# A change to a kernel

A Trainium2 kernel in raw Bass. Each change is traced through the code before it is run; then its result is given, and at the end why.

## The inputs

From the reference program:

~~~python
D_MODEL = 1024
BATCH = 1
SEQ = 128
DEPTH = 2
DEC_BATCH = 1
DEC_SEQ = 512
PAST_LEN = 128
GRID_W = 64
Q_BLOCK = 128
ROPE_THETA = 10000.0
DIFF_HEADS = 4
DIFF_HEAD_DIM = 64
DIFF_V_DIM = 2 * DIFF_HEAD_DIM
DIFF_QK_WIDTH = DIFF_HEADS * 2 * DIFF_HEAD_DIM
DIFF_WIDTH = DIFF_HEADS * DIFF_V_DIM
GQA_HEADS = 8
GQA_KV_HEADS = 2
GQA_HEAD_DIM = 64
GQA_GROUP = GQA_HEADS // GQA_KV_HEADS
GQA_WIDTH = GQA_HEADS * GQA_HEAD_DIM
GQA_KV_WIDTH = GQA_KV_HEADS * GQA_HEAD_DIM
FOURIER_GROUPS = 4
FOURIER_GROUP_DIM = 128
FOURIER_WIDTH = FOURIER_GROUPS * FOURIER_GROUP_DIM
N_BRANCH = 3
BRANCH_WIDTH = 512
IN_SIZES = (DIFF_QK_WIDTH, DIFF_QK_WIDTH, DIFF_WIDTH, GQA_WIDTH, GQA_KV_WIDTH, GQA_KV_WIDTH,
            FOURIER_WIDTH, N_BRANCH * D_MODEL)
IN_COLS = sum(IN_SIZES)
PEER_HEADS = 8
PEER_KEYS = 128
PEER_EXPERTS = PEER_KEYS * PEER_KEYS
PEER_QUERY_DIM = 128
PEER_HALF = PEER_QUERY_DIM // 2
PEER_TOPK = 16
PEER_CHUNK = 128
DEEPNORM_ALPHA = (2 * DEPTH) ** 0.25
def setup_inputs(seed: int = 0) -> dict:
    key = jax.random.key(seed)
    ks = jax.random.split(key, 24)
    def nrm(k, shape, scale):
        return jax.random.normal(k, shape, jnp.float32) * scale
    d = D_MODEL
    return {
        'x_prompt': nrm(ks[0], (BATCH, SEQ, d), 1.0),
        'x_sample': nrm(ks[1], (DEC_BATCH, DEC_SEQ, d), 1.0),
        'cache_diff_k': nrm(ks[2], (DEC_BATCH, DEPTH, PAST_LEN, DIFF_HEADS, 2 * DIFF_HEAD_DIM), 1.0),
        'cache_diff_v': nrm(ks[3], (DEC_BATCH, DEPTH, PAST_LEN, DIFF_HEADS, DIFF_V_DIM), 1.0),
        'cache_gqa_k': nrm(ks[4], (DEC_BATCH, DEPTH, PAST_LEN, GQA_KV_HEADS, GQA_HEAD_DIM), 1.0),
        'cache_gqa_v': nrm(ks[5], (DEC_BATCH, DEPTH, PAST_LEN, GQA_KV_HEADS, GQA_HEAD_DIM), 1.0),
        'c': nrm(ks[6], (DEC_BATCH, d), 1.0),
        'c_ctx': nrm(ks[7], (d,), 1.0),
        'w_mod': nrm(ks[8], (DEPTH, d, 6 * d), 0.5 * d ** -0.5),
        'b_mod': nrm(ks[9], (DEPTH, 6 * d), 0.01),
        'w_in': nrm(ks[10], (DEPTH, d, IN_COLS), d ** -0.5),
        'diff_lam': nrm(ks[11], (DEPTH, 4, DIFF_HEAD_DIM), 0.1),
        'diff_norm_g': 1.0 + nrm(ks[12], (DEPTH, DIFF_V_DIM), 0.01),
        'q_norm_g': 1.0 + nrm(ks[13], (DEPTH, GQA_HEAD_DIM), 0.01),
        'k_norm_g': 1.0 + nrm(ks[14], (DEPTH, GQA_HEAD_DIM), 0.01),
        'w_branch': nrm(ks[15], (DEPTH, N_BRANCH, BRANCH_WIDTH, d), DEEPNORM_BETA * BRANCH_WIDTH ** -0.5),
        'w_out': nrm(ks[16], (DEPTH, d, d), DEEPNORM_BETA * d ** -0.5),
        'ln_g': 1.0 + nrm(ks[17], (DEPTH, 2, d), 0.01),
        'ln_b': nrm(ks[18], (DEPTH, 2, d), 0.01),
        'peer_wq': nrm(ks[19], (DEPTH, d, PEER_HEADS * PEER_QUERY_DIM), d ** -0.5),
        'peer_subkeys': nrm(ks[20], (DEPTH, PEER_HEADS, 2, PEER_KEYS, PEER_HALF), PEER_HALF ** -0.5),
        'peer_u': nrm(ks[21], (DEPTH, PEER_EXPERTS, d), d ** -0.5),
        'peer_v': nrm(ks[22], (DEPTH, PEER_EXPERTS, d), DEEPNORM_BETA),
    }
def setup_inputs(seed=0):
    import zlib
    import numpy as np
    out = dict(_drawn_inputs(seed))
    spreads = {}
    factors = {'cache_diff_k': 7.599,
     'cache_diff_v': 7.265,
     'cache_gqa_k': 8.0,
     'cache_gqa_v': 8.0,
     'b_mod': 3.993,
     'diff_lam': 8.0,
     'diff_norm_g': 8.0,
     'q_norm_g': 8.0,
     'k_norm_g': 5.68}
    for name, (base, spread) in spreads.items():
        noise = np.random.default_rng([zlib.crc32(name.encode()), seed]).standard_normal(out[name].shape)
        drawn = base * np.exp(spread * noise) if base else spread * noise
        out[name] = __import__('jax').numpy.asarray(drawn.astype(out[name].dtype))
    for name, factor in factors.items():
        out[name] = (out[name] * factor).astype(out[name].dtype)
    return out
~~~

## The kernel

This version passes the check below. Parts that the changes do not touch are left out, as marked.

~~~python
from contextlib import ExitStack
import concourse.bass as bass
from concourse import mybir
from concourse.alu_op_type import AluOpType as ALU
F32 = mybir.dt.float32
F32R = mybir.dt.float32r
U32 = mybir.dt.uint32
ACT = mybir.ActivationFunctionType
AX = mybir.AxisListType
P = 128
D = 1024
KC = D // P
LAYERS = 2
NT = 5
T = NT * P
TH = T // 2
# ... lines 17 to 19 left out
ALPHA = float((2 * LAYERS) ** 0.25)
# ... lines 21 to 23 left out
RING = 4
SLOT = 2048
MOD1, GQ, KV, DQ, DK, DV, FZ, DFT, MOD2 = 0, 8, 10, 11, 13, 15, 17, 19, 21
MERGE, OUT, SUB, WQA, WQB, PEER = 37, 55, 59, 60, 64, 68
NB = KEYS // 2
PER_LAYER = PEER + 2 * NB
POSITION = [n % RING for n in range(WQA)] + [(n - WQA) % 3 for n in range(WQA, PEER)] \
    + [n % RING for n in range(PEER, PER_LAYER)]
FILLS = [POSITION.count(p) for p in range(RING)]
N_STD = 6
# ... lines 34 to 40 stand in the diff
UNITS = 8
N_UNIT = NT * UNITS
TURN_GROUPS = 12
# ... lines 44 to 53 left out
N_V = 10 * NB
PARAM_DMAS = 4
C_ID, C_IOTA, C_COS, C_SIN, C_NSIN, C_ROPEC, C_ROPES, C_ONE, C_LAM = 0, 128, 256, 384, 512, 640, 768, 896, 1024
# ... lines 57 to 63 stand in the diff
        def sem(name):
            return ctx.enter_context(nc.semaphore(name))
        slab_floats = 53200
        slab_at = -(-nc.sbuf_base // 32) * 32
        ctx.enter_context(nc.sbuf_tensor("slab", [P, slab_floats], F32))
        def at(name, shape, offset, dt=F32):
            size = 1
            for s in shape:
                size *= s
            assert offset + size <= slab_floats, (name, offset, size)
            t = nc.alloc_sbuf_tensor_at(name, [P] + list(shape), dt, offset=slab_at + 4 * offset)
            return t, offset + -(-size // 8) * 8
# ... lines 76 to 82 left out
        stats, o = at("stats", [NT, 2, 6], o)
        mv, o = at("mv", [NT, 2], o)
        var, o = at("var", [64], o)
        std, o = at("std", [64], o)
        rstd, o = at("rstd", [64], o)
# ... lines 88 to 91 left out
        rinv, o = at("rinv", [4, 2], o)
        rneg, o = at("rneg", [2], o)
        ring_at = o
# ... lines 95 to 105 stand in the diff
        q_at = o
        qT, o = at("qT", [8, T], o)
        k_at = o
        kT, o = at("kT", [5, 768], o)
        V, o = at("V", [6, 640], o)
        f_at = o
        fT, o = at("fT", [4, T], o)
        ck_at = o
        ckb, _ = at("ckb", [640], ck_at)
        qcur, o = at("qcur", [8, P], ck_at)
        tmp_at = o
        lamp, _ = at("lamp", [2, 64], tmp_at + 4096)
# ... lines 118 to 123 stand in the diff
        pT, t = at("pT", [2, 2, 5, P], t)
        o = t
        mhi, t = at("mhi", [2, SLOT], ck_at, F32R)
        assert t <= tmp_at + 3840
        sg, t = at("sg", [2, T], tmp_at + 3840 + 2 * D)
        mtmp, t = at("mtmp", [T], t)
        otmp, t = at("otmp", [2, 256], t)
        oall, _ = at("oall", [NT, D], z_at)
# ... lines 132 to 138 stand in the diff
        mT_hi, _ = at("mT_hi", [KC, T], q_at, F32R)
        gate1, _ = at("gate1", [2, D], tmp_at + 3840)
        mrow, _ = at("mrow", [1024], slab_floats - 1024)
        o = arena
        stg, o = at("stg", [2, NB, 2, 64], o)
        xn2, _ = at("xn2", [2, D], arena)
        qT2, o = at("qT2", [8, T], o)
        ohA, _ = at("ohA", [4, 4, P], o)
        work, o = at("work", [16, P], o)
        ohE, _ = at("ohE", [2, 4, P], o)
        ohB, _ = at("ohB", [2, 4, P], o + 1024)
        cand, o = at("cand", [8, 256], o)
        score, o = at("score", [16, P], o)
        qcur2, _ = at("qcur2", [8, P], ring_at + POSITION[SUB] * SLOT + 1024)
# ... lines 153 to 173 left out
        lnr2, _ = at("lnr2", [2, D], hi_at)
# ... lines 175 to 178 left out
        PS = ctx.enter_context(nc.psum_tensor("PS", [P, 8 * 512], F32))
        def bank(b, a=0, e=512):
            return PS[:, b * 512 + a:b * 512 + e]
        def two_banks(b, n):
            return PS[:, b * 512:(b + 2) * 512].rearrange("p (b n) -> p b n", b=2)[:, :, 0:n]
        slot_full = [sem(f"slot_full{i}") for i in range(RING)]
        setup = sem("setup")
# ... lines 186 to 198 left out
        row_ready = sem("row_ready")
        var_ready = sem("var_ready")
        std_ready = sem("std_ready")
        xn_ready = sem("xn_ready")
        xT_full = sem("xT_full")
        hT_ready = sem("hT_ready")
        z_full = sem("z_full")
# ... lines 206 to 223 left out
        o_full = sem("o_full")
        o_ready = sem("o_ready")
# ... lines 226 to 233 stand in the diff
        mT_lo_ready = sem("mT_lo_ready")
        mg_full = sem("mg_full")
# ... lines 236 to 238 left out
        out_done = sem("out_done")
# ... lines 240 to 265 left out
        layer_done = sem("layer_done")
        y_stored = sem("y_stored")
        block = ctx.enter_context(nc.Block())
        def wait_slot(eng, l, n, extra=0):
            p = POSITION[n]
            eng.wait_ge(slot_full[p], 16 * (l * FILLS[p] + POSITION[:n].count(p) + 1 + extra))
# ... lines 272 to 292 left out
        def _(sp):
            def load(l, n):
                sp.dma_start(ring[:, POSITION[n], :],
                             weights[bass.ds(l * PER_LAYER + n, 1)].rearrange("o p f -> (o p) f")
                             ).then_inc(slot_full[POSITION[n]], 16)
            with sp.Fori(0, LAYERS) as l:
# ... lines 299 to 309 left out
                with sp.Fori(0, NB // 2 - 2) as i:
                    for u in range(4):
# ... lines 312 to 316 left out
                        sp.dma_start(ring[:, (RING + 1 + u) % RING, :],
                                     weights[bass.ds(l * PER_LAYER + i * 4 + (PEER + RING + 1 + u), 1)]
                                     .rearrange("o p f -> (o p) f")
                                     ).then_inc(slot_full[(RING + 1 + u) % RING], 16)
# ... lines 321 to 327 left out
            sp.wait_ge(layer_done, LAYERS)
# ... lines 329 to 331 left out
        def _(pool):
            pool.dma_start(const[:, :], consts).then_inc(setup, 16)
            pool.dma_start(x[:, :, :], x_in.rearrange("t p d -> p t d")).then_inc(setup, 16)
            pool.dma_start(cnd[:, :, :], cond.rearrange("p (k s) -> p k s", s=2)).then_inc(setup, 16)
            with pool.Fori(0, LAYERS) as l:
                def one(ap):
                    return ap[bass.ds(l, 1)]
                pool.wait_ge(layer_free, l + 1)
                pool.dma_start(bc[:, :], one(bcol).rearrange("o p n -> (o p) n")).then_inc(params, 16)
# ... lines 341 to 346 stand in the diff
                pool.dma_start(one(new_dk).rearrange("o p n -> (o p) n"), z[:, 0, 0, :]).then_inc(kv_stored, 16)
                pool.dma_start(one(new_dv).rearrange("o p n -> (o p) n"), V[:, 0, 0:512]).then_inc(kv_stored, 16)
                pool.dma_start(one(new_gv).rearrange("o p n -> (o p) n"), V[:, 0, 512:640]).then_inc(kv_stored, 16)
# ... lines 350 to 355 stand in the diff
                        g = idxT[:, 2, bass.ds(i * 16 + 4 * u, 4)].unsqueeze(2).broadcast_to([P, 4, P])
                        nc.gpsimd.tensor_tensor(ohB[:, u % 2, :, :], ohE[:, u % 2, :, :], g, ALU.mult).then_inc(oh_ready, 1)
# ... lines 358 to 365 left out
                pool.wait_ge(setup, 48)
# ... lines 367 to 380 left out
            pool.wait_ge(kv_stored, 64 * LAYERS)
        @block.tensor
        def _(pe):
            mm = nc.tensor.matmul
            def group(out, pairs):
                for n, (a, b) in enumerate(pairs):
                    last = mm(out, a, b, start=(n == 0), stop=(n == len(pairs) - 1))
                return last
            def turn(out, in_):
                return nc.tensor.transpose(out, in_, ident)
            with pe.Fori(0, LAYERS) as l:
                def three(out, a_hi, a_lo, b_hi, b_lo, first, final):
                    mm(out, a_hi, b_hi, start=first, stop=False)
                    mm(out, a_hi, b_lo, start=False, stop=False)
                    return mm(out, a_lo, b_hi, start=False, stop=final)
                def modulation(slot, out, extra=0):
                    wait_slot(pe, l, slot, extra)
                    w = ring[:, slot % RING, :].rearrange("p (k n) -> p k n", k=KC)
                    group(out, [(cnds[:, c, :], w[:, c, :]) for c in range(KC)]).then_inc(mod_full, 1)
# ... lines 400 to 408 left out
                for n in range(2):
                    mod_columns(layer_at(l, N_COL, n + 1), bank(0, 16 * n, 16 * n + 16))
                def ln_turn(part, src):
                    for t in range(NT):
                        pe.wait_ge(xn_ready, layer_at(l, 10, 5 * part + t + 1))
                        for h in range(2):
                            j = 10 * part + 2 * t + h
                            if 2 * t + h >= 4:
                                pe.wait_ge(hT_ready, layer_at(l, N_HT, j - 3))
                            for c in range(4):
                                last = turn(bank(4 + j % 4, c * P, c * P + P), src[:, t % 2, (4 * h + c) * P:(4 * h + c + 1) * P])
                            last.then_inc(xT_full, 1)
# ... lines 421 to 434 stand in the diff
                    if j >= 2:
                        pe.wait_ge(tr_ready, layer_at(l, N_TR, j - 1))
                    for c, a in enumerate(ins):
                        last = turn(bank(4 + j % 2, c * P, c * P + P), a)
# ... lines 439 to 462 left out
                pe.wait_ge(z_ready, layer_at(l, N_Z, N_Z))
# ... lines 464 to 498 left out
                def attend(t, nk):
# ... lines 500 to 521 left out
                    def turn_probs(u, m):
# ... lines 523 to 526 left out
                        src = wd[:, u % 2, :] if u < 4 else prob[:, u % 2, m, :]
# ... lines 528 to 559 left out
                for w in range(2):
                    pe.wait_ge(diag_ready, layer_at(l, 2, w + 1))
                    for s in range(2):
                        for h in range(2):
                            last = mm(bank(4 * w + 2 * s + h), const[:, C_ONE:C_ONE + P], diag[:, w, s, 4 * h:4 * h + 4, :],
                                      start=True, stop=True)
                    last.then_inc(row_full, 1)
                pe.wait_ge(row_ready, layer_at(l, 2, 2))
                pe.wait_ge(dn_ready, l + 1)
                for t in range(NT):
                    for h in range(2):
                        j = 2 * t + h
                        if j >= 4:
                            pe.wait_ge(br_ready, layer_at(l, N_BR, j - 3))
                        for c in range(4):
# ... lines 575 to 581 stand in the diff
                        wb = ring[:, (slot + 1) % RING, :].rearrange("p (c n) -> p c n", c=4)
                        for dc in range(4):
                            j = 8 * n + 4 * half + dc
# ... lines 585 to 587 left out
                            wg_hi = mhi[:, g % 2, :].rearrange("p (c n) -> p c n", c=KC)
                            wg_lo = ring_lo[:, split_slot(g) % RING, :].rearrange("p (c n) -> p c n", c=KC)
# ... lines 590 to 593 left out
                            for th in range(2):
                                ts = slice(th * TH, th * TH + TH)
# ... lines 596 to 600 left out
                            for th in range(2):
                                ts = slice(th * TH, th * TH + TH)
                                src = [fT[:, c, ts] if n == 2 else brT[:, 4 * n + c, ts] for c in range(4)]
# ... lines 604 to 606 left out
                pe.wait_ge(mT_lo_ready, layer_at(l, KC, KC))
                for k in range(4):
                    pe.wait_ge(mlo_ready, layer_at(l, N_MSPLIT, 12 + k + 1))
                    w_hi = mhi[:, k % 2, :].rearrange("p (c n) -> p c n", c=KC)
                    w_lo = ring_lo[:, (OUT + k) % RING, :].rearrange("p (c n) -> p c n", c=KC)
                    for t in range(NT):
                        j = 5 * k + t
                        if j >= 4:
                            pe.wait_ge(out_done, layer_at(l, N_OUT, j - 3))
# ... lines 616 to 668 left out
                def up(b, s, wait_gelu=True):
                    uh = ring_hi[:, s, :].rearrange("p (c j n) -> p c j n", c=KC, j=2)
                    ul = ring_lo[:, s, :].rearrange("p (c j n) -> p c j n", c=KC, j=2)
                    for j in range(2):
                        if wait_gelu:
                            pe.wait_ge(gelu_ready, l * (2 * NB) + b * 2 + (j - 1))
                        for c in range(KC):
                            for th in range(2):
                                ts = slice(th * TH, th * TH + TH)
# ... lines 678 to 696 left out
                up(0, PEER % RING, wait_gelu=False)
# ... lines 698 to 721 left out
        def _(act):
            A = nc.scalar.activation
            act.wait_ge(setup, 48)
            A(cnds[:, :, :], cnd[:, :, :], ACT.Silu).then_inc(cond_ready, 1)
            used = lamw[:, 11:12]
            nc.scalar.copy(used, const[:, 0:1]).then_inc(tile_expanded, 1)
            with act.Fori(0, LAYERS) as l:
# ... lines 729 to 731 left out
                def modulate(part):
                    for t in range(NT):
                        s = 0 if t == 0 else 1
                        for h in range(2):
                            j = 10 * part + 2 * t + h
                            act.wait_ge(xT_full, layer_at(l, N_HT, j + 1))
                            for c in range(4):
                                k = 4 * h + c
                                q = 24 * part + k
# ... lines 741 to 746 stand in the diff
                        act.wait_ge(col_full, n)
                    nc.scalar.copy(mrow[0:2, :], src).then_inc(mrow_ready, 1)
                for n in range(2):
                    mod_rows(layer_at(l, N_MOD, 4 * n + 4), layer_at(l, N_COL, n) if n else None, PS[0:2, 1024 * n:1024 * n + 1024])
# ... lines 751 to 757 stand in the diff
                        j = 5 * k + t
                        act.wait_ge(z_full, layer_at(l, N_Z, j + 1))
                        src = bank(j % 4, 0, 256)
                        if k < 2:
                            dst = z[:, 0, t, :].rearrange("p (c v d) -> p c v d", c=4, v=2)[:, :, k, :]
                            last = nc.scalar.copy(dst, src.rearrange("p (c d) -> p c d", c=4))
                        elif k == 2:
                            nc.scalar.copy(zk[:, t, :], src[:, 0:P])
                            last = nc.scalar.copy(V[:, t, 512:640], src[:, P:256])
                        else:
                            n = (k - 3) // 2
                            cols = slice(256 * ((k - 3) % 2), 256 * ((k - 3) % 2) + 256)
# ... lines 770 to 775 stand in the diff
                    act.wait_ge(tr_full, layer_at(l, N_TR, j + 1))
                    src = bank(4 + j % 2, 0, n * P)
                    if dst.ndim == 3:
                        src = src.rearrange("p (c n) -> p c n", c=n)
                    nc.scalar.copy(dst, src).then_inc(tr_ready, 1)
# ... lines 781 to 804 left out
                def dft_out2(k):
                    act.wait_ge(f2_full, layer_at(l, N_F, k + 1))
                    src = bank(6 + k % 2)
                    if k == 0:
                        nc.scalar.copy(fT[:, :, 0:P], src.rearrange("p (g n) -> p g n", g=4)).then_inc(f2_ready, 1)
                    else:
                        nc.scalar.copy(fT[:, k - 1, P:T], src).then_inc(f2_ready, 1)
# ... lines 812 to 816 left out
                def attend(t, nk):
# ... lines 818 to 820 left out
                    cols = slice(0, P) if nk == 1 else bass.ds(t * P, P)
                    nc.scalar.copy(qcur[:, :, :], qT[:, :, cols]).then_inc(qcur_ready, 1)
# ... lines 823 to 831 left out
                    def probs_out(u, m):
# ... lines 833 to 836 left out
                        if nk == 1:
                            nc.scalar.copy(pT[:, u % 2, m, 0, :], four[:, 0:P]).then_inc(pT_ready, 1)
                        else:
                            nc.scalar.copy(pT[:, u % 2, m, 0:4, :].rearrange("p k n -> p (k n)"), four)
                            nc.scalar.copy(pT[:, u % 2, m, 4, :], fifth).then_inc(pT_ready, 1)
# ... lines 842 to 852 left out
                    attend(t, 5)
                for w, dst in enumerate((gate1, gate2)):
                    act.wait_ge(row_full, layer_at(l, 2, w + 1))
# ... lines 856 to 862 stand in the diff
                        act.wait_ge(br_full, layer_at(l, N_BR, j + 1))
                        nc.scalar.copy(brT[:, 4 * h:4 * h + 4, t * P:t * P + P],
                                       bank(j % 4).rearrange("p (c n) -> p c n", c=4)).then_inc(br_ready, 1)
                def slot_hi(g):
                    wait_slot(act, l, split_slot(g))
                    nc.scalar.copy(mhi[:, g % 2, :], ring[:, split_slot(g) % RING, :]).then_inc(mhi_ready, 1)
                def merged_hi(c):
                    act.wait_ge(mg_done, layer_at(l, N_MG, 16 + c + 1))
                    nc.scalar.copy(mT_hi[:, c, :], mT[:, c, :]).then_inc(mT_hi_ready, 1)
# ... lines 872 to 891 left out
                for j in range(4):
                    act.wait_ge(q_full, layer_at(l, N_Q, j + 1))
                    nc.scalar.copy(qT2[:, 2 * j:2 * j + 2, 0:P],
                                   bank(4 + j, 0, 256).rearrange("p (h n) -> p h n", h=2)).then_inc(q_ready, 1)
                act.drain()
                def query_tile(t):
                    cols = slice(t * P, t * P + P) if isinstance(t, int) else bass.ds(t * P, P)
                    nc.scalar.copy(qcur2[:, :, :], qT2[:, :, cols]).then_inc(qcur2_ready, 1)
                def copy_scores(t):
                    act.wait_ge(sc_full, l * NT + t + 1)
                    nc.scalar.copy(score[:, :, :].rearrange("p s n -> p (s n)"), PS[:, 0:2048]).then_inc(score_ready, 1)
                def expand_tile(t, first=False, final=False):
# ... lines 904 to 908 left out
                    nc.scalar.copy(idxT[:, :, :].rearrange("p a n -> p (a n)"), bank(4, 0, 3 * P)).then_inc(idxT_ready, 1)
                    if not final:
                        copy_scores(t + 1)
                    for half in range(2):
# ... lines 913 to 915 left out
                        with act.Fori(0, 4) as i:
                            for u in range(4):
                                act.wait_ge(quad_full, l * N_QUAD + t * QUADS + i * 4 + (16 * half + u + 1))
                                nc.scalar.copy(st[:, :, bass.ds(i * 16 + 4 * u, 4)],
                                               bank(4 + u).rearrange("p (t j) -> p j t", t=4)).then_inc(quad_ready, 1)
# ... lines 921 to 925 left out
                    nc.scalar.copy(used, const[:, 0:1]).then_inc(tile_expanded, 1)
# ... lines 927 to 929 left out
                for j in range(4, N_Q):
                    act.wait_ge(q_full, layer_at(l, N_Q, j + 1))
                    nc.scalar.copy(qT2[:, j - 4, P:T], bank(4 + j % 4)).then_inc(q_ready, 1)
# ... lines 933 to 939 left out
                nc.scalar.copy(hT_hi[:, :, :], hT[:, :, :]).then_inc(hhi_ready, 1)
                def split_hi(s, n):
                    act.wait_ge(slot_full[s], 16 * (l * FILLS[s] + n + (POSITION[:PEER].count(s) + 1)))
                    nc.scalar.copy(ring_hi[:, s, :], ring[:, s, :]).then_inc(hi_ready, 1)
# ... lines 944 to 967 left out
        def _(dve):
            tt, ts_, copy = nc.vector.tensor_tensor, nc.vector.tensor_scalar, nc.vector.tensor_copy
            stt = nc.vector.scalar_tensor_tensor
            reduce = nc.vector.tensor_reduce
            dve.wait_ge(setup, 48)
            nc.vector.memset(lamw[:, 10:11], 0.0).then_inc(ring_free, 1)
            copy(lamw[:, 8:10], const[:, 0:2]).then_inc(layer_free, 1)
# ... lines 975 to 991 stand in the diff
                    for t in range(NT):
                        if t >= 2:
# ... lines 994 to 1006 stand in the diff
                    tt(x[:, :, :], x[:, :, :], g, ALU.mult)
                    dve.drain()
                    last = tt(x[:, :, :], x[:, :, :], b, ALU.add)
                    return last
                dve.wait_ge(params, layer_at(l, 16 * PARAM_DMAS, 16 * PARAM_DMAS))
                lv = row[:, 0:256].rearrange("p (a b d) -> p a b d", a=2, b=2)
                tt(lamp[:, :, :], lv[:, :, 0, :], lv[:, :, 1, :], ALU.mult)
                dve.drain()
                reduce(lamw[:, 0:2], lamp[:, :, :], AX.X, ALU.add).then_inc(lam_sum, 1)
                dve.wait_ge(lam_exp, l + 1)
                tt(lamw[:, 4:5], lamw[:, 2:3], lamw[:, 3:4], ALU.subtract)
                copy(lamw[:, 6:7], const[:, bass.ds(l * 2 + (C_LAM + 1), 1)])
                dve.drain()
                tt(lamw[:, 4:5], lamw[:, 4:5], const[:, bass.ds(l * 2 + C_LAM, 1)], ALU.add)
                dve.drain()
                ts_(lamw[:, 5:6], lamw[:, 4:5], -1.0, None, ALU.mult)
                dve.wait_ge(col_full, layer_at(l, N_COL, 2))
                cols = PS[:, 0:64].rearrange("p (q s) -> p q s", s=2)
                tt(modc[:, 0:8, :], cols[:, 0:8, :], bc[:, 0:8].unsqueeze(2).broadcast_to([P, 8, 2]), ALU.add)
# ... lines 1026 to 1031 stand in the diff
                    c = ropec.unsqueeze(2).broadcast_to([P, 4, heads, 32])
                    s = ropes.unsqueeze(2).broadcast_to([P, 4, heads, 32])
                    r = [rot[:, n, 0:4 * heads * 32].rearrange("p (t h f) -> p t h f", t=4, h=heads) for n in range(4)]
                    tt(r[0], xe, c, ALU.mult)
                    tt(r[1], xo, s, ALU.mult)
                    tt(r[2], xe, s, ALU.mult)
                    tt(r[3], xo, c, ALU.mult)
                    dve.drain()
                    tt(xe, r[0], r[1], ALU.subtract)
                    return tt(xo, r[2], r[3], ALU.add)
                gq = z[:, 0, :, :].rearrange("p t (h d) -> p (t h) d", d=64)
                gk = zk[:, :, :].rearrange("p t (h d) -> p (t h) d", d=64)
                dve.wait_ge(z_ready, layer_at(l, N_Z, 15))
# ... lines 1045 to 1050 left out
                ts_(var[:, 0:50], var[:, 0:50], 1.0 / 64, EPS, ALU.mult, ALU.add).then_inc(var_ready, 1)
# ... lines 1052 to 1062 left out
                for buf, done in ((1, 25), (0, 35)):
                    dve.drain()
                    dve.wait_ge(z_ready, layer_at(l, N_Z, done))
# ... lines 1066 to 1068 left out
                def attend(t, nk):
# ... lines 1070 to 1073 left out
                    def maxima(u):
# ... lines 1075 to 1079 left out
                        ts_(nbias[:, u % 2, :], smx[:, u % 2, :], -SCALE, None, ALU.mult).then_inc(mx_ready, 1)
                    def weights_of(u):
# ... lines 1082 to 1094 left out
                        stt(wd[:, b, 0:w], prob[:, b, 0, 0:w], rinv[:, u % 4, 0:1], prob[:, b, 1, 0:w],
                            ALU.mult, ALU.add).then_inc(w_ready, 1)
# ... lines 1097 to 1127 left out
                ts_(modc[:, 32:40, :], modc[:, 32:40, :], 1.0, None, ALU.add).then_inc(mod_ready, 1)
# ... lines 1129 to 1132 left out
                reduce(var[:, 0:20], sq[:, :].rearrange("p (n d) -> p n d", d=P), AX.X, ALU.add)
                dve.drain()
                ts_(var[:, 0:20], var[:, 0:20], 1.0 / P, EPS, ALU.mult, ALU.add).then_inc(var_ready, 1)
                root_wait(2)
                nc.vector.reciprocal(rstd[:, 0:20], std[:, 0:20])
                dve.drain()
                ts_(rstd[:, 0:20], rstd[:, 0:20], lamw[:, 6:7], None, ALU.mult)
                dve.drain()
                tt(dv4, dv4, rstd[:, 0:20].rearrange("p (t h) -> p t h", t=NT).unsqueeze(3).broadcast_to([P, NT, 4, P]),
                   ALU.mult)
# ... lines 1143 to 1150 stand in the diff
                    tt(ring_lo[:, p, :], ring[:, p, :], mhi[:, g % 2, :].bitcast(F32), ALU.subtract).then_inc(mlo_ready, 1)
                def merged_lo(c):
                    dve.wait_ge(mT_hi_ready, layer_at(l, KC, c + 1))
                    tt(mT_lo[:, c, :], mT[:, c, :], mT_hi[:, c, :].bitcast(F32), ALU.subtract).then_inc(mT_lo_ready, 1)
                slot_lo(0)
                slot_lo(1)
                for j in range(N_MG):
# ... lines 1158 to 1163 left out
                    if n == 0:
                        tt(m, two_banks(b, TH), s, ALU.mult).then_inc(mg_done, 1)
                    else:
                        tt(tm, two_banks(b, TH), s, ALU.mult)
                        dve.drain()
                        tt(m, m, tm, ALU.add).then_inc(mg_done, 1)
                        dve.drain()
                    if j % 2:
                        slot_lo(j // 2 + 2)
                    if j >= 18:
# ... lines 1174 to 1179 stand in the diff
                    cols = slice(256 * k, 256 * k + 256)
# ... lines 1181 to 1192 stand in the diff
                with dve.Fori(0, NT) as t:
                    dve.wait_ge(score_ready, l * NT + t + 1)
# ... lines 1195 to 1229 left out
                    tt(pv[:, :, :], pv[:, :, :], pm[:, 8:16].unsqueeze(2).broadcast_to([P, 8, TOPK]),
                       ALU.subtract).then_inc(best_ready, 1)
# ... lines 1232 to 1252 left out
                    tt(idx[:, 2, :].rearrange("p (h k) -> p h k", h=8), pw[:, :, :],
                       pm[:, 8:16].unsqueeze(2).broadcast_to([P, 8, TOPK]), ALU.mult).then_inc(idx_ready, 1)
# ... lines 1255 to 1273 left out
                tt(hT_lo[:, :, :], hT[:, :, :], hT_hi[:, :, :].bitcast(F32), ALU.subtract).then_inc(hlo_ready, 1)
                def split_lo(s, n):
                    dve.wait_ge(hi_ready, l * N_SPLIT + n + 1)
                    tt(ring_lo[:, s, :], ring[:, s, :], ring_hi[:, s, :].bitcast(F32), ALU.subtract).then_inc(split_ready, 1)
                def weigh(b, j, u, gcount):
# ... lines 1279 to 1286 left out
                    tt(W_lo[:, u, j, :], wtmp[:, :], W_hi[:, u, j, :].bitcast(F32), ALU.subtract).then_inc(W_ready, 1)
                    dve.drain()
                def add_up(b, n0, n1, par):
                    for n in range(n0, n1):
# ... lines 1291 to 1293 left out
                        tt(a, a, bank(4 + (10 * par + n) % 4), ALU.add).then_inc(v_done, 1)
# ... lines 1295 to 1315 left out
                for t in range(NT):
                    tt(acc[:, t, :], acc[:, t, :], gate2[:, 0 if t == 0 else 1, :], ALU.mult)
                dve.drain()
                stt(x[:, :, :].rearrange("p t d -> p (t d)"), x[:, :, :].rearrange("p t d -> p (t d)"), ALPHA,
# ... lines 1320 to 1326 stand in the diff
    f = np.float64
    n = np.arange(P)
# ... lines 1329 to 1347 left out
def weight_stream(np, w_mod, w_in, w_branch, w_out, peer_wq, peer_subkeys, peer_u, peer_v, dft):
# ... lines 1349 to 1375 left out
    return out.reshape(LAYERS * PER_LAYER, P, SLOT)
def build(nc):
    def dram(name, shape, kind):
        return nc.dram_tensor(name, shape, F32, kind=kind).ap()
    ins = {n: dram(n, s, "ExternalInput") for n, s in (
        ("weights", (LAYERS * PER_LAYER, P, SLOT)), ("consts", (P, NCONST)), ("x_in", (NT, P, D)),
        ("cond", (P, 2 * KC)), ("bcol", (LAYERS, P, 48)), ("rows", (LAYERS, 512)),
        ("lnrows", (LAYERS * 2, 2, D)), ("cache_k", (LAYERS, P, 640)), ("cache_v", (LAYERS, P, 640)))}
    outs = {n: dram(n, s, "ExternalOutput") for n, s in (
# ... lines 1385 to 1391 stand in the diff
    rows = np.concatenate([i["diff_lam"].reshape(LAYERS, 256), i["q_norm_g"], i["k_norm_g"], i["diff_norm_g"]], 1)
    b = i["b_mod"]
    return {
        "weights": weight_stream(np, i["w_mod"], i["w_in"], i["w_branch"], i["w_out"], i["peer_wq"],
                                 i["peer_subkeys"], i["peer_u"], i["peer_v"], dft),
        "consts": table,
        "x_in": np.concatenate([i["x_prompt"].reshape(1, P, D), i["x_sample"].reshape(4, P, D)], 0),
        "cond": c(np.stack([i["c_ctx"], i["c"][0]], -1).reshape(KC, P, 2).transpose(1, 0, 2).reshape(P, 2 * KC)),
        "bcol": c(b.reshape(LAYERS, 48, P).transpose(0, 2, 1)),
        "rows": rows,
# ... lines 1402 to 1419 left out
~~~

## The check

Each version is built for the chip and then run in the instruction-level simulator with its race detector on. The run must end, and the outputs must be finite and agree with the reference within bounds. A version can fail by a data race, a semaphore race, a deadlock, NaN or inf, wrong values, a read of memory that it has not written, or a refusal by the build. The simulator fills memory that was never written with NaN and refuses most reads of bytes that still belong to an earlier tile.

## Change 1, to the kernel above

~~~diff
--- before.py
+++ after.py
@@ -34,7 +34,8 @@
 N_MOD = 24
 N_COL = 6
 N_HT = 20
-N_Z = 55
+N_IN = 11
+N_Z = 5 * N_IN
 N_BLK = 4
 N_TR = 18
 N_F = 5
@@ -57,7 +58,7 @@
 NCONST = 1028
 def layer_at(l, per_layer, n):
     return l * per_layer + n
-def trunk(nc, weights, consts, x_in, cond, bcol, rows, lnrows, cache_k, cache_v,
+def trunk(nc, weights, consts, x_in, cond, bcol, rows, lnrows, cache_k, cache_v, x_wait,
           y, new_dk, new_dv, new_gk, new_gv, gate_matrix):
     ctx = ExitStack()
     with ctx:
@@ -95,11 +96,13 @@
         ring, o = at("ring", [RING, SLOT], o)
         ht_at = o
         hT, o = at("hT", [KC, T], o)
+        x_at = o
         x, o = at("x", [NT, D], o)
         gate2, o = at("gate2", [2, D], o)
         arena = o
         ring_lo, _ = at("ring_lo", [RING, SLOT], ring_at, F32R)
         hT_lo, _ = at("hT_lo", [KC, T], ht_at, F32R)
+        h_hi, _ = at("h_hi", [KC, T], x_at, F32R)
         z_at = o
         z, o = at("z", [2, NT, 512], o)
         zk, o = at("zk", [NT, P], o)
@@ -118,6 +121,8 @@
         xn, _ = at("xn", [2, D], tmp_at)
         sq, _ = at("sq", [2560], tmp_at)
         rot, _ = at("rot", [4, 1024], tmp_at)
+        in_hi = [at("in_hi0", [SLOT], f_at, F32R)[0],
+                 at("in_hi1", [SLOT], tmp_at + 4224, F32R)[0]]
         acs, _ = at("acs", [2, 2, 512], tmp_at)
         prob, t = at("prob", [2, 2, 640], tmp_at)
         wd, t = at("wd", [2, 640], t)
@@ -132,7 +137,7 @@
         mT, _ = at("mT", [KC, T], z_at)
         brT, _ = at("brT", [8, T], q_at)
         diag, t = at("diag", [2, 2, KC, P], k_at)
-        h_hi, t = at("h_hi", [KC, T], k_at, F32R)
+        x_mix, t = at("x_mix", [NT, D], k_at)
         lnr, t = at("lnr", [2, D], t)
         assert t <= f_at
         mT_lo, _ = at("mT_lo", [KC, T], z_at, F32R)
@@ -226,8 +231,12 @@
         dn_ready = sem("dn_ready")
         br_full = sem("br_full")
         br_ready = sem("br_ready")
-        hm_hi = sem("hm_hi")
-        hm_lo = sem("hm_lo")
+        x_away = sem("x_away")
+        x_back = sem("x_back")
+        h_hi_ready = sem("h_hi_ready")
+        h_lo_ready = sem("h_lo_ready")
+        in_hi_ready = sem("in_hi_ready")
+        in_lo_ready = sem("in_lo_ready")
         mhi_ready = sem("mhi_ready")
         mlo_ready = sem("mlo_ready")
         mT_hi_ready = sem("mT_hi_ready")
@@ -341,6 +350,12 @@
                 pool.dma_start(row[:, :], one(rows).rearrange("o n -> (o n)").partition_broadcast(P)).then_inc(params, 16)
                 pool.dma_start(ckb[:, :], one(cache_k).rearrange("o p n -> (o p) n")).then_inc(params, 16)
                 pool.dma_start(V[:, 5, :], one(cache_v).rearrange("o p n -> (o p) n")).then_inc(params, 16)
+                pool.dma_start(one(x_wait).rearrange("o t p d -> p (o t) d"), x[:, :, :]).then_inc(x_away, 16)
+                for k in range(N_IN):
+                    p = POSITION[GQ + k]
+                    pool.wait_ge(in_hi_ready, layer_at(l, N_IN, k + 1))
+                    nc.gpsimd.tensor_tensor(ring_lo[:, p, :], ring[:, p, :], in_hi[k % 2][:, :].bitcast(F32),
+                                            ALU.subtract).then_inc(in_lo_ready, 1)
                 pool.wait_ge(blk_ready, layer_at(l, N_BLK, 2))
                 pool.dma_start(one(new_gk).rearrange("o p n -> (o p) n"), zk[:, 0, :]).then_inc(kv_stored, 16)
                 pool.wait_ge(z_ready, layer_at(l, N_Z, 5 * 9))
@@ -350,6 +365,9 @@
                 pool.wait_ge(o_ready, layer_at(l, N_UNIT, N_UNIT))
                 pool.dma_start(lnr[:, :, :], lnrows[bass.ds(l * 2, 1)].rearrange("o a n -> (o a n)")
                                .partition_broadcast(P)).then_inc(ln1_rows, 16)
+                pool.wait_ge(setup, 48)
+                pool.wait_ge(row_ready, layer_at(l, 2, 2))
+                pool.dma_start(x_mix[:, :, :], one(x_wait).rearrange("o t p d -> p (o t) d")).then_inc(x_back, 16)
                 with pool.Fori(0, NT) as t:
                     def gate_quad(i, u):
                         pool.wait_ge(eq_ready, l * N_QUAD + t * QUADS + i * 4 + (u + 1))
@@ -421,14 +439,19 @@
                 ln_turn(0, xn)
                 pe.wait_ge(hT_ready, layer_at(l, N_HT, 10))
                 def project(k):
-                    wait_slot(pe, l, GQ + k)
-                    w = ring[:, (GQ + k) % RING, :].rearrange("p (k n) -> p k n", k=KC)
+                    pe.wait_ge(in_lo_ready, layer_at(l, N_IN, k + 1))
+                    w_hi = in_hi[k % 2][:, :].rearrange("p (k n) -> p k n", k=KC)
+                    w_lo = ring_lo[:, POSITION[GQ + k], :].rearrange("p (k n) -> p k n", k=KC)
                     for t in range(NT):
                         j = 5 * k + t
+                        if k == 0:
+                            pe.wait_ge(h_lo_ready, layer_at(l, NT, t + 1))
                         if j >= 4:
                             pe.wait_ge(z_ready, layer_at(l, N_Z, j - 3))
-                        group(bank(j % 4, 0, 256), [(hT[:, c, t * P:t * P + P], w[:, c, :])
-                                                    for c in range(KC)]).then_inc(z_full, 1)
+                        for c in range(KC):
+                            last = three(bank(j % 4, 0, 256), h_hi[:, c, t * P:t * P + P], hT_lo[:, c, t * P:t * P + P],
+                                         w_hi[:, c, :], w_lo[:, c, :], c == 0, c == KC - 1)
+                        last.then_inc(z_full, 1)
                 tr = [0]
                 def qk_turn(ins):
                     j = tr[0]
@@ -575,7 +598,6 @@
                             last = turn(bank(j % 4, c * P, c * P + P), oall[:, t, (4 * h + c) * P:(4 * h + c + 1) * P])
                         last.then_inc(br_full, 1)
                 pe.wait_ge(br_ready, layer_at(l, N_BR, N_BR))
-                pe.wait_ge(hm_lo, l + 1)
                 for n in range(3):
                     for half in range(2):
                         slot = MERGE + 6 * n + 3 * half
@@ -741,6 +763,9 @@
                                 last = A(hT[:, k, t * P:t * P + P], bank(4 + j % 4, c * P, c * P + P), ACT.Identity,
                                          bias=modc[:, q, s:s + 1], scale=modc[:, q + 8, s:s + 1])
                             last.then_inc(hT_ready, 1)
+                        if part == 0:
+                            act.drain()
+                            nc.scalar.copy(h_hi[:, :, t * P:t * P + P], hT[:, :, t * P:t * P + P]).then_inc(h_hi_ready, 1)
                 def mod_rows(slots, n, src):
                     act.wait_ge(mod_full, slots)
                     if n is not None:
@@ -751,7 +776,15 @@
                 act.wait_ge(lam_sum, l + 1)
                 A(lamw[:, 2:4], lamw[:, 0:2], ACT.Exp).then_inc(lam_exp, 1)
                 root(0, NT)
+                def in_slot_hi(k):
+                    if k < N_IN:
+                        wait_slot(act, l, GQ + k)
+                        nc.scalar.copy(in_hi[k % 2][:, :], ring[:, POSITION[GQ + k], :]).then_inc(in_hi_ready, 1)
+                in_slot_hi(0)
+                in_slot_hi(1)
                 act.wait_ge(mod_ready, layer_at(l, 2, 1))
+                act.wait_ge(x_away, 16 * (l + 1))
+                act.wait_ge(xn_ready, layer_at(l, 10, NT))
                 modulate(0)
                 def project(k):
                     for t in range(NT):
@@ -770,6 +803,7 @@
                             dst = [z[:, 1, t, cols], z[:, 0, t, cols], V[:, t, cols], z[:, 1, t, cols]][n]
                             last = nc.scalar.copy(dst, src)
                         last.then_inc(z_ready, 1)
+                    in_slot_hi(k + 2)
                 tr = [0]
                 def qk_out(dst, n):
                     j = tr[0]
@@ -856,7 +890,6 @@
                     nc.scalar.copy(dst[:, :, :].rearrange("p s n -> p (s n)"),
                                    PS[:, 2048 * w:2048 * w + 2048]).then_inc(row_ready, 1)
                 root(2, 20)
-                nc.scalar.copy(h_hi[:, :, :], hT[:, :, :]).then_inc(hm_hi, 1)
                 for t in range(NT):
                     for h in range(2):
                         j = 2 * t + h
@@ -975,17 +1008,21 @@
             with dve.Fori(0, LAYERS) as l:
                 def root_wait(k):
                     dve.wait_ge(std_ready, layer_at(l, N_STD, k + 1))
-                def statistics():
+                def statistics(src):
                     for t in range(NT):
                         for h in range(2):
-                            nc.vector.bn_stats(stats[:, t, h, :], x[:, t, 512 * h:512 * h + 512])
+                            nc.vector.bn_stats(stats[:, t, h, :], src[:, t, 512 * h:512 * h + 512])
                     dve.drain()
                     for t in range(NT):
                         nc.vector.bn_aggr(mv[:, t, :], stats[:, t, :, :].rearrange("p a b -> p (a b)"))
                     dve.drain()
                     ts_(var[:, 0:NT], mv[:, :, 1], EPS, None, ALU.add).then_inc(var_ready, 1)
-                def ln_out(part, k, dst, src_ready=None):
-                    statistics()
+                def h_low(t):
+                    ts = slice(t * P, t * P + P)
+                    dve.wait_ge(h_hi_ready, layer_at(l, NT, t + 1))
+                    tt(hT_lo[:, :, ts], hT[:, :, ts], h_hi[:, :, ts].bitcast(F32), ALU.subtract).then_inc(h_lo_ready, 1)
+                def ln_out(part, k, dst):
+                    statistics(x)
                     root_wait(k)
                     nc.vector.reciprocal(rstd[:, 0:NT], std[:, 0:NT])
                     dve.drain()
@@ -994,13 +1031,13 @@
                             dve.wait_ge(xT_full, layer_at(l, N_HT, 10 * part + 2 * (t - 1)))
                         ts_(dst[:, t % 2, :], x[:, t, :], mv[:, t, 0:1], rstd[:, t:t + 1],
                             ALU.subtract, ALU.mult).then_inc(xn_ready, 1)
-                def post_norm(k, rows_sb):
-                    statistics()
+                def post_norm(k, src, rows_sb):
+                    statistics(src)
                     root_wait(k)
                     nc.vector.reciprocal(rstd[:, 0:NT], std[:, 0:NT])
                     dve.drain()
                     for t in range(NT):
-                        ts_(x[:, t, :], x[:, t, :], mv[:, t, 0:1], rstd[:, t:t + 1], ALU.subtract, ALU.mult)
+                        ts_(x[:, t, :], src[:, t, :], mv[:, t, 0:1], rstd[:, t:t + 1], ALU.subtract, ALU.mult)
                     dve.drain()
                     g = rows_sb[:, 0, :].unsqueeze(1).broadcast_to([P, NT, D])
                     b = rows_sb[:, 1, :].unsqueeze(1).broadcast_to([P, NT, D])
@@ -1026,6 +1063,8 @@
                 stt(modc[:, 8:16, :], cols[:, 8:16, :], 1.0, bc[:, 8:16].unsqueeze(2).broadcast_to([P, 8, 2]),
                     ALU.add, ALU.add).then_inc(mod_ready, 1)
                 ln_out(0, 0, xn)
+                for t in range(NT):
+                    h_low(t)
                 def rotary(v, heads):
                     e = v.rearrange("p t h (f two) -> p t h f two", two=2)
                     xe, xo = e[:, :, :, :, 0], e[:, :, :, :, 1]
@@ -1143,8 +1182,6 @@
                 dve.drain()
                 tt(dv4, dv4, row[:, 384:512].unsqueeze(1).unsqueeze(1).broadcast_to([P, NT, 4, P]),
                    ALU.mult).then_inc(dn_ready, 1)
-                dve.wait_ge(hm_hi, l + 1)
-                tt(hT_lo[:, :, :], hT[:, :, :], h_hi[:, :, :].bitcast(F32), ALU.subtract).then_inc(hm_lo, 1)
                 def slot_lo(g):
                     p = split_slot(g) % RING
                     dve.wait_ge(mhi_ready, layer_at(l, N_MSPLIT, g + 1))
@@ -1174,6 +1211,7 @@
                         merged_lo(j - 18)
                 merged_lo(6)
                 merged_lo(7)
+                dve.wait_ge(x_back, 16 * (l + 1))
                 for j in range(N_OUT):
                     k, t = j // 5, j % 5
                     s = 0 if t == 0 else 1
@@ -1181,12 +1219,12 @@
                     dve.wait_ge(out_full, layer_at(l, N_OUT, j + 1))
                     tt(otmp[:, j % 2, :], bank(j % 4, 0, 256), gate1[:, s, cols], ALU.mult)
                     dve.drain()
-                    stt(x[:, t, cols], x[:, t, cols], ALPHA, otmp[:, j % 2, :], ALU.mult, ALU.add).then_inc(out_done, 1)
+                    stt(x_mix[:, t, cols], x_mix[:, t, cols], ALPHA, otmp[:, j % 2, :], ALU.mult, ALU.add).then_inc(out_done, 1)
                     if j in (4, 9):
                         slot_lo(13 + (j + 1) // 5)
                 dve.drain()
                 dve.wait_ge(ln1_rows, 16 * (l + 1))
-                post_norm(3, lnr)
+                post_norm(3, x_mix, lnr)
                 dve.drain()
                 ln_out(1, 4, xn2)
                 scores = score
@@ -1320,7 +1358,7 @@
                     acc[:, :, :].rearrange("p t d -> p (t d)"), ALU.mult, ALU.add)
                 dve.drain()
                 dve.wait_ge(ln2_rows, 16 * (l + 1))
-                post_norm(5, lnr2).then_inc(layer_done, 1)
+                post_norm(5, x, lnr2).then_inc(layer_done, 1)
                 dve.drain()
                 copy(lamw[:, 8:10], const[:, 0:2]).then_inc(layer_free, 1)
 def constants(np):
@@ -1385,7 +1423,8 @@
         ("y", (NT, P, D)), ("new_dk", (LAYERS, P, 512)), ("new_dv", (LAYERS, P, 512)),
         ("new_gk", (LAYERS, P, P)), ("new_gv", (LAYERS, P, P)))}
     gate_matrix = dram("gate_matrix", (NB, P, 2 * T), "Internal")
-    trunk(nc, **ins, **outs, gate_matrix=gate_matrix)
+    x_wait = dram("x_wait", (LAYERS, NT, P, D), "Internal")
+    trunk(nc, **ins, **outs, gate_matrix=gate_matrix, x_wait=x_wait)
 def layouts(np, i):
     c = np.ascontiguousarray
     table, dft = constants(np)
~~~

### Trace

1. The hunks in diff order.
- Constants: `N_IN = 11`, and `N_Z = 5 * N_IN`, still 55.
- `trunk` gains the DRAM tensor `x_wait`.
- `h_hi` moves from `k_at` to `x_at`, on top of `x`.
- `in_hi` is new: two 2048-float F32R buffers at `f_at` and `tmp_at + 4224`.
- `x_mix` takes `h_hi`'s old place at `k_at`, followed by `lnr`.
- Semaphores: `hm_hi` and `hm_lo` go; `x_away`, `x_back`, `h_hi_ready`, `h_lo_ready`, `in_hi_ready` and `in_lo_ready` come.
- Pool: stores `x` to `x_wait`, runs eleven subtractions into `ring_lo`, and later loads `x_mix`.
- PE: `project` becomes a three-product matmul; the wait on `hm_lo` goes.
- ACT: `modulate` writes `h_hi` per tile; `in_slot_hi` is added; two waits stand before `modulate(0)`; the old `h_hi` copy goes.
- DVE: `statistics` and `post_norm` take a source, `h_low` is added, the old `hT_lo` subtraction goes, and the out projection works on `x_mix`.
- `build` declares `x_wait`.

2. Sizes. `h_hi` is 8·640 = 5120 floats and `x` is 5·1024 = 5120, so the alias fits exactly. From `k_at`, `x_mix` plus `lnr` is 5120 + 2048 = 7168, against `kT` 3840 + `V` 3840 = 7680 up to `f_at`, so `assert t <= f_at` holds. `in_hi0` needs 2048 of `fT`'s 2560 floats. `in_hi1` starts at 4224, where `lamp` (4096 + 128) ends, and past `rot`'s 4096. `tmp_at` cannot be formed from the printed lines, so its distance to `mrow` stays open.

3. Does Pool's store of `x` read it before it is loaded? In layer 0 Pool first passes `pool.wait_ge(layer_free, l + 1)`. That increment comes from DVE's copy, which follows `dve.wait_ge(setup, 48)`, the count of the three setup DMAs. In layer 1 it follows `post_norm(5, x, lnr2)` and `dve.drain()`. The source is ready both times.

4. Does `h_hi` overwrite `x` too early? Its readers then are the store and DVE's `ln_out`. ACT waits `x_away` ≥ 16(l+1) and `xn_ready` ≥ 10l + 5. One DMA increments `x_away` per layer, and the Trainium skill's DMA page says the full 16 means all data landed. The second wait requires all five normalised tiles. The overwrite itself is covered, but that second wait stands before the whole of `modulate(0)`, so its producers must be able to finish without `modulate(0)`.

5. Can DVE make five `xn_ready` increments first? `xn` has two slots, `dst[:, t % 2, :]`. For `t >= 2` DVE waits `xT_full` ≥ 20l + 2(t-1) in part 0. Layer 0:
- t = 0 and t = 1: no wait; `xn_ready` reaches 2.
- t = 2: needs `xT_full` ≥ 2.
- t = 3: needs `xT_full` ≥ 4.
- t = 4: needs `xT_full` ≥ 6.

6. What can PE supply? `ln_turn(0, xn)` increments `xT_full` once per (t, h).
- t = 0, h = 0 and 1: `xn_ready` ≥ 1, banks 4 and 5; `xT_full` = 2.
- t = 1, h = 0 and 1: `xn_ready` ≥ 2, banks 6 and 7; `xT_full` = 4.
- t = 2, h = 0: j = 4 and 2t + h = 4, so `pe.wait_ge(hT_ready, layer_at(l, N_HT, j - 3))` asks for `hT_ready` ≥ 1 before bank 4 is reused.

DVE therefore completes t = 2 and t = 3, leaving `xn_ready` at 4. It then waits for `xT_full` = 6, while the count stands at 4.

7. Who raises `hT_ready` to 1? The printed increment is in `modulate`, after the four activations of one half tile, and N_HT = 20 is exactly two parts of ten. In part 0 the first increment comes from `modulate(0)`. ACT sits in front of it at `act.wait_ge(xn_ready, layer_at(l, 10, NT))`, value 5 in layer 0. `modulate(0)` would itself have waited only on `xT_full` ≥ 1, which is already met.

8. The cycle closes: ACT waits for the fifth `xn_ready`; DVE's fifth tile waits for the sixth `xT_full`; PE's fifth turn waits for the first `hT_ready`; ACT gives that only after its wait. Could a different order save it? Each stream runs its own waits in order, and no printed line increments these semaphores from Pool or SP. Nor is the count loose from a previous layer: all three targets include `l` times the per-layer total.

9. Does something stop the run earlier? `root(0, NT)` precedes these waits and depends on `var_ready`, which `statistics(x)` gives. `in_slot_hi(0)` and `in_slot_hi(1)` need weight slots 8 and 9; nothing in them depends on `modulate(0)`. `mod_ready` comes before `ln_out` on DVE. Pool's two subtractions read SBUF only, which respects the PSUM ban on that engine. It then waits for `in_hi_ready` 3, which ACT gives only after `project(0)`, so Pool is idle as well.

10. The remaining places. `project(k)` waits for `in_lo_ready` k + 1, one increment per k, which matches. `in_slot_hi(k + 2)` follows ACT's five waits on `z_full` for k, so `in_hi[k % 2]` is rewritten only after its matmuls. `h_low(t)` waits for `h_hi_ready`, given after `hT` and the drain. `x_mix` is loaded after `row_ready` 2, and DVE reads it after `x_back`. None of these is reached in layer 0.

11. Weighing. The cycle in step 8 depends on counts alone and arises on every schedule, in the first layer's first normalisation. The unformed distance in step 2 is only a possibility. The forecast is a stop in which ACT, DVE and PE wait on one another.

Verdict before the run: it deadlocks (chance of passing: 3 in 100).

### Result

The version deadlocked.

~~~text
DeadlockException: Deadlock detected!
simulate(): machine quiescent with 15 timeline(s) still parked — deadlock:
  Core 0: PE waits for ACT, ACT waits for DVE, DVE waits for PE.
  The program has branches, so an instruction said to be still to come may never run.
  Core 0: PE is stuck at I-1361 (Matmult, kernel.py:408): hT_ready (Sem123) is 0 and must be >= 1. ACT I-7382 (Activation, kernel.py:763) would add 1, but comes 4 instructions after I-10877, where ACT is stuck; 19 more instructions would add to it.
  Core 0: ACT is stuck at I-10877 (FusedRegOps, just before kernel.py:763): xn_ready (Sem121) is 4 and must be >= 5. DVE I-9119 (TensorScalarPtr, kernel.py:1032) adds 1 on each pass of its loop, and DVE is stuck in that loop at I-9134; 9 more instructions would add to it.
  Core 0: DVE is stuck at I-9134 (TensorScalarP
~~~

## Trying a fix

Step 8 found it: PE lacks `hT_ready` 1 (0), ACT `xn_ready` 5 (4); DVE's line is cut. Only the `h_hi` copies must follow all five reads of `x`, because each strided slice crosses every tile; the wait belongs after the activations, before those copies.

~~~diff
--- before.py
+++ after.py
@@ -764,6 +764,8 @@
                                          bias=modc[:, q, s:s + 1], scale=modc[:, q + 8, s:s + 1])
                             last.then_inc(hT_ready, 1)
-                        if part == 0:
-                            act.drain()
+                    if part == 0:
+                        act.wait_ge(xn_ready, layer_at(l, 10, NT))
+                        act.drain()
+                        for t in range(NT):
                             nc.scalar.copy(h_hi[:, :, t * P:t * P + P], hT[:, :, t * P:t * P + P]).then_inc(h_hi_ready, 1)
                 def mod_rows(slots, n, src):
@@ -785,5 +787,4 @@
                 act.wait_ge(mod_ready, layer_at(l, 2, 1))
                 act.wait_ge(x_away, 16 * (l + 1))
-                act.wait_ge(xn_ready, layer_at(l, 10, NT))
                 modulate(0)
                 def project(k):
~~~

ACT can now raise `hT_ready`, so PE supplies `xT_full` 6 and DVE finishes its fifth tile. The wait and drain still protect `x` and `hT` before the copies, and `h_hi_ready` keeps five increments per layer. No space changes. The remaining risk is a hidden fault in the unreached projection, ring reuse or `x_mix` traffic, whose left-out waits cannot be checked. A pass is more likely than not. Chance of passing: 72 in 100.

The patched version passed the check.

The pass confirms that moving the wait opens the cycle and that the paths behind it hold in the simulator; the patched version was not run on a chip. It cures the fault. It gives up copying `h_hi` tile by tile between activations, which the counts do not require: after the first tile's activations `hT_ready` is 2, enough for PE to bring `xT_full` to 6, so a wait before the first copy inside the loop would by the counts open the cycle too (not run). The moved wait adds no order, since the last half tile's `xT_full` 10 implies it. The `x_away` wait still precedes `modulate(0)`, although only the copies need it.

## Why change 1 failed

A wait may not demand more than its producers can finish without what the waiter does only after that wait. Here the two `xn` slots and the four banks hold fewer than five tiles, and the waiter itself frees the banks.

In the kernel before the change, `h_hi` did not lie on `x`, and `modulate(0)` followed the `mod_ready` wait directly, so banks were released half tile by half tile.

The rule comes from the code's own waits and the message. The version was not run on a chip, but it would hang there too: the Trainium skill's page on debugging hangs lists an unsatisfiable set of semaphore waits as a usual cause.

The trace in hindsight. The forecast was right, by the true cause. Steps 4 to 8 decided it and hold. The message's 9 and 19 further increments fit the per-layer totals of 10 and 20. Step 2 left the distance from `tmp_at` to `mrow` open because lines are left out; the message shows that the build completed, so the slab was not overrun, but no printed assertion would refuse an overlap with `mrow`, and only the patched version's pass in the simulator speaks against a harmful one. The later accesses in step 10 were first reached in the patched version, which passed.

To carry over. When a wait for a whole phase is put in front of a consumer so that an aliased buffer can be reused, count the producer's slots and banks: if they hold fewer tiles than the wait demands and only what that consumer does after the wait frees them, the engines lock.
